# A change to a kernel

A Trainium2 kernel in raw Bass. Each change is traced through the code before it is run; then its result is given, and at the end why.

## The inputs

From the reference program:

~~~python
D_MODEL = 1024
BATCH = 1
SEQ = 512
DEPTH = 2
MLA_HEADS = 8
MLA_NOPE_DIM = 128
MLA_ROPE_DIM = 64
MLA_V_DIM = 128
MLA_Q_RANK = 384
MLA_KV_RANK = 256
ROPE_THETA = 10000.0
SWA_Q_HEADS = 16
SWA_KV_HEADS = 4
SWA_HEAD_DIM = 64
WINDOW = 128
REL_BUCKETS = 32
REL_MAX_DIST = 128
D_FF = 4 * D_MODEL
BLOCK = 128
LN_EPS = 1e-5
RMS_EPS = 1e-6
DEPTH_2 = 1
CHUNK = 64
Q_BLOCK = 128
EPS = 1e-6
MLSTM_HEADS = 4
MLSTM_HD = D_MODEL // MLSTM_HEADS
MLSTM_W = MLSTM_HEADS * MLSTM_HD
CONV_K = 4
DIFF_HEADS = 8
DIFF_HD = D_MODEL // (2 * DIFF_HEADS)
DIFF_W = DIFF_HEADS * 2 * DIFF_HD
RET_HEADS = 4
RET_HD = D_MODEL // RET_HEADS
RET_W = RET_HEADS * RET_HD
FFN_HIDDEN = -(-8 * D_MODEL // (3 * 256)) * 256
IN_SIZES = (MLSTM_W, MLSTM_W, MLSTM_W, MLSTM_W, MLSTM_HEADS, MLSTM_HEADS,
            DIFF_W, DIFF_W, DIFF_W,
            RET_W, RET_W, RET_W, RET_W,
            3 * D_MODEL)
N_IN = sum(IN_SIZES)
_drawn_inputs = setup_inputs
def setup_inputs(seed=0):
    out = dict(first_inputs(seed))
    for name, value in second_inputs(seed + 1).items():
        if name != "x":
            out[name + "_2"] = value
    return out
def setup_inputs(seed=0):
    import zlib
    import numpy as np
    out = dict(_drawn_inputs(seed))
    spreads = {}
    factors = {'mla_g_q': 8.0,
     'mla_g_kv': 8.0,
     'swa_sinks': 8.0,
     'rel_bias': 2.801,
     'diff_lambda_2': 4.661}
    for name, (base, spread) in spreads.items():
        noise = np.random.default_rng([zlib.crc32(name.encode()), seed]).standard_normal(out[name].shape)
        drawn = base * np.exp(spread * noise) if base else spread * noise
        out[name] = __import__('jax').numpy.asarray(drawn.astype(out[name].dtype))
    for name, factor in factors.items():
        out[name] = (out[name] * factor).astype(out[name].dtype)
    return out
~~~

## The kernel

This version passes the check below. Parts that the changes do not touch are left out, as marked.

~~~python
import numpy as np
from contextlib import ExitStack
P = 128
S = 512
T = S // P
D = 1024
KD = D // P
CH = 2048
MLA_HEADS, NOPE, ROPE, VDIM, QR, KVR = 8, 128, 64, 128, 384, 256
SWA_KV, SWA_DH, WINDOW, BUCKETS = 4, 64, 128, 32
SWA_G = 4
D_FF = 4 * D
# ... lines 13 to 15 left out
LN_EPS, RMS_EPS = 1e-5, 1e-6
MLA_SCALE = (NOPE + ROPE) ** -0.5
BIG = float(2.0 ** 100)
DIFF_SCALE = 64 ** -0.5
LAM_INIT = 0.2
# ... lines 21 to 27 stand in the diff
    ("ot", 0, 1, 2, 2, 0, 0),
    ("wo1", 4, 3, 2, 2, 2, 0),
    ("mlp1", 32, 8, 32, 0, 8, 16),
    ("pre", 0, 1, 2, 2, 0, 0),
# ... lines 32 to 34 left out
    ("ret", 16, 8, 32, 8, 4, 8),
# ... lines 36 to 43 left out
BASE, _at = {}, [0] * 6
for _name, *_n in PLAN:
    BASE[_name] = tuple(_at)
# ... lines 47 to 82 left out
class Tally:
    def __init__(self, sem):
        self.sem, self.base, self.k, self.i, self.per = sem, 0, 0, 0, 0
    def enter(self, i, per):
        self.base, self.k, self.i, self.per = self.base + self.k, 0, i, per
    def leave(self, n):
        assert self.k == self.per, (self.k, self.per)
        self.base, self.k, self.i, self.per = self.base + n * self.per, 0, 0, 0
# ... lines 91 to 96 left out
def build(nc, a, out):
# ... lines 98 to 100 left out
    ALU, ACT, AX = mybir.AluOpType, mybir.ActivationFunctionType, mybir.AxisListType
    ds = bass.ds
    ctx = ExitStack()
    def sb(name, shape, dt=F32):
        return ctx.enter_context(nc.sbuf_tensor(name, shape, dt))
    def sem(name):
        return ctx.enter_context(nc.semaphore(name))
    X = sb("X", [P, T, D])
    Y = sb("Y", [P, T, D])
    XH, XL = sb("XH", [P, KD, S], F32R), sb("XL", [P, KD, S], F32R)
    YH, YL = sb("YH", [P, KD, S], F32R), sb("YL", [P, KD, S], F32R)
    RAW = [sb(f"RAW{s}", [P, CH]) for s in range(2)]
    WH = [sb(f"WH{s}", [P, CH], F32R) for s in range(2)]
    WL = [sb(f"WL{s}", [P, CH], F32R) for s in range(2)]
    GB = sb("GB", [P, 2, D])
    ident, identR = sb("ident", [P, P]), sb("identR", [P, P], F32R)
    ones = sb("ones", [P, P])
    causalR, futureR = sb("causalR", [P, P], F32R), sb("futureR", [P, P], F32R)
# ... lines 119 to 123 left out
    scr = nc.dram_tensor("toeplitz", (16, P, 3 * P), F32, kind="Internal").ap()
    A = [ctx.enter_context(nc.psum_tensor(f"A{t}", [P, S], F32)) for t in range(4)]
    B = [ctx.enter_context(nc.psum_tensor(f"B{m}", [P, S], F32)) for m in range(2)]
    C = [ctx.enter_context(nc.psum_tensor(f"C{m}", [P, S], F32)) for m in range(2)]
    def cut(at, *shape):
        n = int(np.prod(shape))
        assert at + n <= 10240
        v = ar[:, at:at + n]
        if len(shape) == 2:
            v = v.rearrange("p (a b) -> p a b", a=shape[0])
        if len(shape) == 3:
            v = v.rearrange("p (a b c) -> p a b c", a=shape[0], b=shape[1])
        return v
    def grid(t, k, n, at=0):
        return t[:, at:at + k * n].rearrange("p (k n) -> p k n", k=k)
    def f32(ap):
        return ap.bitcast(F32)
    def tok(t):
        return slice(t * P, (t + 1) * P)
# ... lines 143 to 148 left out
    hi_ready, lo_ready = sem("hi_ready"), sem("lo_ready")
    chunk_done = sem("chunk_done")
    tok_done = sem("tok_done")
    feat_done = sem("feat_done")
    a_free = [sem(f"a_free{t}") for t in range(4)]
    b_free = [sem(f"b_free{m}") for m in range(2)]
    c_free = [sem(f"c_free{m}") for m in range(2)]
# ... lines 156 to 162 left out
    def s_(name):
        if name not in stage_sems:
            stage_sems[name] = sem(name)
        return stage_sems[name]
# ... lines 167 to 172 left out
    def norm(name, t):
        return T * NORMS.index(name) + t
    mlp_squared, mlp_hi, mlp_lo = sem("mlp_squared"), sem("mlp_hi"), sem("mlp_lo")
    def mlp_tile(name, n):
# ... lines 177 to 182 stand in the diff
    def eight_banks(a, b, c, a_first):
        four = [(A[t], a_free[t], a) for t in range(4)]
        rest = [(B[m], b_free[m], b // 2) for m in range(2)] + [(C[m], c_free[m], (c + 1 - m) // 2) for m in range(2)]
        return four + rest if a_first else rest + four
    def banks_of(name):
        phase, a, b, first = {"xt": ("xt", 0, 0, True), "ln0": ("wo0", 2, 0, False), "ln1": ("mlp0", 8, 32, False),
                              "ot": ("ot", 0, 0, True), "ln2": ("wo1", 2, 0, False), "pre": ("pre", 0, 0, False),
                              "yt": ("yt", 0, 0, True), "post": ("wout", 2, 0, False)}[name]
        _, ra, rb, n0, _, _ = BASE[phase]
# ... lines 192 to 196 left out
    def wait_tok(e, t, g, c):
        if t < 3:
            e.wait_ge(tok_done, 3 * g + t + 1)
        else:
            e.wait_ge(chunk_done, c + 1)
    def wait_feat(e, m, f, c):
        if m == 0:
            e.wait_ge(feat_done, f + 1)
        else:
            e.wait_ge(chunk_done, c + 1)
    cosT, sinT = xtmp[:, 0, :], xtmp[:, 1, :]
# ... lines 208 to 215 stand in the diff
    W_B, W_S, W_PT = cut(5120, 2, 4, 256), cut(7168, 2, 4, 256), cut(9216, 2, S)
    G_I, G_F, G_T, G_L = cut(0, S), cut(512, S), cut(1024, S), cut(1536, S)
    G_B, G_U, G_EM, G_0, G_M = cut(2048, S), cut(2560, S), cut(3072, S), cut(3584, S), cut(9232, S)
    L_Q, L_K, L_V, L_A = cut(0, 2, S), cut(1024, 2, S), cut(2048, T, 258), cut(3080, T, S)
    L_H, L_O, L_M = cut(5128, T, 256), cut(6152, T, 256), cut(7176, S)
    L_PRE, L_ACC, DECAY = cut(7688, 2, 516), cut(8720, S), cut(7176, 4, S)
    F_V, F_Q, F_K, F_A = cut(0, T, D), cut(4096, 2, S), cut(5120, 2, S), cut(6144, 2, S)
    F_P = [cut(7168, 2, S), GB[:, 0, :].rearrange("p (e n) -> p e n", e=2)]
    F_PT, F_H, ALIBI = cut(8192, T, S), xtmp[:, 0, :], xtmp[:, 1, :]
    F_O = GB[:, 1, :].rearrange("p (e n) -> p e n", e=2)
    DIFF_STEPS, HEADS = 32, 8
# ... lines 227 to 230 left out
    NM, SUM, RINV = 76, 84, 92
    W_MAX, W_NEG, W_SUM, W_ES, W_DEN, W_INV, NEGSINK, LAM = 100, 108, 116, 124, 132, 140, 148, 164
    NEGHALF, EPSILON = 168, 172
    U_COL, EM_COL, H_DEN, H_INV, H_SS, H_R, SLOPE = 192, 208, 224, 228, 232, 236, 240
    def stat(at, n=1):
        return st[:, at:at + n]
# ... lines 237 to 239 left out
    def _(sp):
        def load_x(t):
            sp.dma_start(X[:, t, :], a["x"][0, tok(t), :]).then_inc(x_in[t], 16)
        sp.dma_start(ident[:], a["c_ident"]).then_inc(ident_in, 16)
        def load(c, s, *pieces, more=None):
            if not isinstance(c, int) or c >= 2:
                sp.wait_ge(lo_ready, c - 1)
            for dst, src in pieces[:-1]:
                sp.dma_start(dst, src).then_inc(more or raw_more[s], 16)
            dst, src = pieces[-1]
            sp.dma_start(dst, src).then_inc(raw_in[s], 16)
        def rows(w):
            return w.rearrange("(k p) n -> p k n", p=P)
        def load_tokens(c0, w, halves=2):
# ... lines 254 to 266 left out
        for kh in range(2):
# ... lines 268 to 270 left out
        for kh in range(2):
            g, w, r0 = grid(RAW[kh], 4, 512), w_in[:, 4 * kh:4 * kh + 4, :], QR + KVR
            half = ROPE // 2
            load(2 + kh, slot(2 + kh),
                 (g[:, :, 256:320], w[:, :, r0:r0 + ROPE]), (g[:, :, 320:384], w[:, :, r0:r0 + ROPE]),
                 *[(g[:, :, 384 + half * q:384 + half * q + half],
                    w[:, :, r0 + half * (1 - q % 2):r0 + half * (1 - q % 2) + half]) for q in range(4)],
                 (g[:, :, 0:KVR], w[:, :, QR:QR + KVR]))
        c0 = BASE["pair"][0]
# ... lines 280 to 296 stand in the diff
        for j, src in enumerate((w_kv[:, :, 0:256], w_q[:, :, 0:256], w_kv[:, :, 256:512],
                                 w_q[:, :, 256:512], w_q[:, :, 512:768], w_q[:, :, 768:1024])):
            load(c0 + j, slot(c0 + j), (grid(RAW[slot(c0 + j)], 8, 256), src))
        load_tokens(BASE["wo1"][0], a["swa_w_o"][0])
        load_mlp(BASE["mlp1"][0], a["mlp_w_up"][1], a["mlp_w_down"][1])
        w = rows(a["w_in_2"][0])
        OFF = dict(mq=0, mk=D, mv=2 * D, mo=3 * D, gate_if=4 * D, dq=4 * D + 8, dk=5 * D + 8, dv=6 * D + 8,
                   rq=7 * D + 8, rk=8 * D + 8, rv=9 * D + 8, rg=10 * D + 8, gates=11 * D + 8)
        c0 = BASE["if"][0]
# ... lines 306 to 317 left out
        def load_mix(c0, n, w_o):
            for h in range(2):
                for kh in range(2):
                    c = c0 + 4 * h + kh
                    at = OFF["gates"] + n * D + 512 * h
# ... lines 323 to 331 left out
        c0 = BASE["diff"][0]
# ... lines 333 to 337 left out
        for n in range(2):
            c, at = c0 + HEADS + n, OFF["gates"] + D + 256 * n
            load(c, slot(c), (grid(RAW[slot(c)], 8, 256), w[:, :, at:at + 256]))
        c0, w_o = BASE["mix2"][0], rows(a["w_diff_out_2"][0])
        for n, (src, at) in enumerate(((w_o, 0), (w, OFF["gates"] + D + 512), (w_o, 512))):
# ... lines 343 to 346 left out
        c0, w_up, w_down = BASE["ffn"][0], rows(a["w_ffn_in_2"][0]), rows(a["w_ffn_out_2"][0])
# ... lines 348 to 364 left out
    def _(pe):
        def mm(dst, l, r, first, last):
            return nc.tensor.matmul(dst, l, r, start=first, stop=last)
        def mm3(dst, lh, ll, rh, rl, first, last):
            mm(dst, lh, rh, first, False)
            mm(dst, lh, rl, False, False)
            return mm(dst, ll, rh, False, last)
        def tokens(c, s, xh, xl, k0, nk, n, rnd, first=True, last=True, ready=None):
            pe.wait_ge(lo_ready, c + 1)
            wh, wl = grid(WH[s], nk, n), grid(WL[s], nk, n)
            for t in range(T):
                if first:
                    pe.wait_ge(a_free[t], rnd)
                for j in range(nk):
                    k = k0 + j
                    if ready and t == 0:
                        ready(k)
                    m = mm3(A[t][:, 0:n], xh[:, k, tok(t)], xl[:, k, tok(t)], wh[:, j, :], wl[:, j, :],
                            first and j == 0, last and j == nk - 1)
                if t == T - 1:
                    m.then_inc(chunk_done, 1)
                elif last:
                    m.then_inc(tok_done, 1)
        def tokens_full(c0, r0, xh, xl, ready=None):
# ... lines 389 to 392 left out
        def features(c, s, xh, xl, use, use1=None, ready=None):
            pe.wait_ge(lo_ready, c + 1)
            wh, wl = grid(WH[s], KD, 256), grid(WL[s], KD, 256)
# ... lines 396 to 408 left out
        def transposed_tiles(name, src, done):
            banks = banks_of(name)
# ... lines 411 to 421 left out
        def ready_of(name):
            banks = banks_of(name)
# ... lines 424 to 429 left out
        _, ra, rb, n0, _, _ = BASE["in"]
        for kh in range(2):
            tokens(kh, slot(kh), XH, XL, 4 * kh, 4, QR, ra, kh == 0, kh == 1, ready_of("xt"))
        for kh in range(2):
            c, s = 2 + kh, slot(2 + kh)
            pe.wait_ge(lo_ready, c + 1)
            wh, wl = grid(WH[s], 4, 512), grid(WL[s], 4, 512)
# ... lines 437 to 445 left out
            for m in range(2):
# ... lines 447 to 449 left out
                if m == 1:
                    r.then_inc(chunk_done, 1)
# ... lines 452 to 458 left out
        mm(C[(n0 + 1) % 2][0:16, 0:3 * P], RELB, ONEHOT, True, True).then_inc(s_("vec_t"), 1)
        for k in range(5):
            u = n0 + 2 + k
            pe.wait_ge(c_free[u % 2], u // 2)
            for t in range(T):
                pe.wait_ge(a_free[t], ra + (1 if k < 3 else 2))
                r = nc.tensor.transpose(C[u % 2][:, tok(t)], C_N[:, t, tok(k)], ident[:])
            r.then_inc(s_("in_t"), 1)
        c_all_free(pe, n0 + 7)
        pe.wait_ge(masks_done, 1)
# ... lines 469 to 526 stand in the diff
            c0, ra, rb, _, _, _ = BASE[name]
            with pe.Fori(0, 4) as i:
                c = c0 + 8 * i
                for j in range(4):
                    features(c + j, slot(c0 + j), XH, XL, rb // 2 + 4 * i + j, None, None if j else ready_of(before))
# ... lines 532 to 538 left out
        c0, ra, rb, n0, _, _ = BASE["swa"]
# ... lines 540 to 543 left out
        def query_part(p):
            g, m, half = 1 + p // 4, p // 2 % 2, p % 2
            c = c0 + 2 + g
            wh, wl = grid(WH[slot(c)], KD, 256), grid(WL[slot(c)], KD, 256)
            if p % 4 == 0:
                pe.wait_ge(lo_ready, c + 1)
# ... lines 550 to 555 left out
            if half:
                r.then_inc(chunk_done if m else feat_done, 1)
        def block_scores(j):
# ... lines 559 to 567 left out
            for q in range(2):
                for e in range(2):
                    rows = slice(64 * e, 64 * e + 64)
# ... lines 571 to 614 left out
        c0, _, rb, n0, _, _ = BASE["if"]
        s = slot(c0)
        pe.wait_ge(lo_ready, c0 + 1)
        wh, wl = grid(WH[s], KD, 256), grid(WL[s], KD, 256)
# ... lines 619 to 661 left out
        c0, ra, rb, n0, _, _ = BASE["ml"]
# ... lines 663 to 701 left out
        c0, ra, rb, n0, _, _ = BASE["ret"]
# ... lines 703 to 718 left out
        c0, ra, rb, n0, _, _ = BASE["diff"]
# ... lines 720 to 811 left out
        c0, ra, _, n0, _, _ = BASE["mix2"]
        for b in range(2):
            pe.wait_ge(c_free[b], (n0 - b) // 2)
# ... lines 815 to 818 left out
        for kh in range(2):
            tokens(c0 + 2 + kh, slot(c0 + 2 + kh), XH, XL, 4 * kh, 4, 512, ra + 1, kh == 0, kh == 1)
        for kh in range(2):
# ... lines 822 to 826 left out
        c, ra, rb, _, _, _ = BASE["ffn"]
        use, done = rb // 2, 0
        for n, tiles in enumerate((8, 8, 6)):
# ... lines 830 to 833 left out
            for h in range(2):
                for kh in range(2):
                    nk = min(4, tiles - 4 * kh)
                    pe.wait_ge(s_("ffn_y"), done - tiles + 4 * kh + nk)
# ... lines 838 to 840 left out
    def _(act):
        def split(c, per=0, i=0, more=None):
            if c >= CHUNKS:
                return
            s = slot(c)
            act.wait_ge(raw_in[s], 16 * (c // 2 + 1) + i * (16 * (per // 2)))
            if more is not None:
# ... lines 848 to 854 stand in the diff
        def hi_transposed(name, dst, g=None, b=None):
            for k, (bank, _, _) in enumerate(banks_of(name)):
                act.wait_ge(turned, turn(name, k + 1))
                if b is not None:
                    x = nc.scalar.activation(dst[:, k, :], bank[:], ACT.Identity, bias=vec[:, b + k:b + k + 1])
                else:
                    x = copy(dst[:, k, :], bank[:], 1.0 if g is None else vec[:, g + k:g + k + 1])
                x.then_inc(turned_hi, 1)
        act.wait_ge(ident_in, 16)
        copy(identR[:], ident[:]).then_inc(masks_done, 1)
# ... lines 865 to 867 left out
        split(2, more=16 * 6)
        act.wait_ge(s_("st_zero"), 1)
        def latents(n, wait, at, width):
            for t in range(T):
                wait(t)
                nc.scalar.activation(C_N[:, t, at:at + width], A[t][:, 0:width], ACT.Square, scale=width ** -0.5,
                                     accum_out=stat(SS + 4 * n + t)).then_inc(s_("in_ss"), 1)
            for t in range(T):
                act.wait_ge(s_("in_r"), 4 * n + t + 1)
                nc.scalar.activation(C_N[:, t, at:at + width], A[t][:, 0:width], ACT.Copy,
# ... lines 878 to 884 stand in the diff
        act.wait_ge(consts_done, 1)
        for k in range(5):
            act.wait_ge(s_("in_t"), k + 1)
            g = (GQ + k) if k < 3 else (GKV + k - 3)
# ... lines 889 to 927 stand in the diff
        def normalize(name, t):
            act.wait_ge(norm_root, norm(name, t + 1))
            nc.scalar.activation(Y[:, t, :], Y[:, t, :], ACT.Identity, scale=stat(RS + t),
                                 bias=stat(NMR + t)).then_inc(norm_scaled, 1)
        splits(BASE["wo0"][0] + 1, 3)
# ... lines 933 to 935 left out
        def mlp(name):
            c0, _, _, _, _, f0 = BASE[name]
            with act.Fori(0, 4) as i:
                for j in range(4):
                    split(c0 + j + 1, 8, i)
                    for m in range(2):
                        if m == 0:
                            act.wait_ge(feat_done, f0 + j + 1 + i * 4)
                        else:
                            act.wait_ge(chunk_done, c0 + j + 1 + i * 8)
                        nc.scalar.activation(R_T[:, m, :], B[m][:], ACT.Relu).then_inc(b_free[m], 1)
                        act.wait_ge(mlp_squared, mlp_tile(name, 0) + 8 * i + 2 * j + m + 1)
                        copy(YH[:, 2 * j + m, :], SQ_T[:, m, :]).then_inc(mlp_hi, 1)
# ... lines 949 to 954 left out
        c0, _, _, _, g0, f0 = BASE["swa"]
        split(c0 + 1)
        for m in range(2):
            wait_feat(act, m, f0, c0)
            copy(W_KG[0:64, 2 * m, :], B[m][0:64, :])
            copy(W_KG[64:128, 2 * m + 1, :], B[m][64:128, :]).then_inc(b_free[m], 1)
        split(c0 + 2)
        def query(g, m):
            act.wait_ge(feat_done, f0 + 2 + g) if m == 0 else act.wait_ge(chunk_done, c0 + (2 if g == 0 else 3 + g))
# ... lines 964 to 966 left out
        for t in range(T):
            wait_tok(act, t, g0, c0 + 2)
            copy(W_V[:, t, :], A[t][:, 0:256]).then_inc(a_free[t], 1)
        def block_exp(j):
            w, z = (2 * P if j % T else P), j % 2
            act.wait_ge(s_("swa_m"), j + 1)
            for h in range(4):
                nc.scalar.activation(W_S[:, z, h, 0:w], W_S[:, z, h, 0:w], ACT.Exp, bias=stat(W_NEG + 4 * z + h),
                                     accum_out=stat(W_SUM + 4 * z + h))
# ... lines 976 to 996 left out
        def mean_square(name, t):
            act.wait_ge(s_(name + "_x"), t + 1)
            nc.scalar.activation(Y[:, t, :], X[:, t, :], ACT.Square, scale=D ** -0.5,
                                 accum_out=stat(H_SS + t)).then_inc(s_(name + "_ss"), 1)
        def over_root(name, t):
            act.wait_ge(s_(name + "_r"), t + 1)
            copy(Y[:, t, :], X[:, t, :], stat(H_R + t)).then_inc(s_(name + "_n"), 1)
# ... lines 1004 to 1015 left out
        nc.scalar.activation(G_L, G_T, ACT.Exp, scale=-1.0).then_inc(s_("if_e"), 1)
        split(BASE["ml"][0] + 1)
        act.wait_ge(s_("if_e"), 1)
        nc.scalar.activation(G_L, G_L, ACT.Ln, bias=1.0).then_inc(s_("if_l"), 1)
        c0, ra, rb, n0, g0, f0 = BASE["ml"]
        def head_rms(name, i, inv):
            for t in range(T):
# ... lines 1023 to 1025 left out
                else:
                    act.wait_ge(s_(name + "_o"), T * i + t + 1)
                    copy(L_H[:, t, :], B[t % 2][:, 0:256]).then_inc(b_free[t % 2], 1)
                u = BASE[name][2] + 4 + t
                act.wait_ge(b_free[t % 2], u // 2 + 1 + i * 4)
                nc.scalar.activation(xtmp[:, t // 2, 256 * (t % 2):256 * (t % 2) + 256], L_H[:, t, :], ACT.Square, scale=256 ** -0.5,
                                     accum_out=stat(H_SS + t)).then_inc(s_(name + "_ss"), 1)
        def head_hi(name, i, n0):
            for m in range(2):
                act.wait_ge(s_(name + "_t"), 2 * i + m + 1)
                copy(YH[:, ds(i * 2 + m, 1), :].rearrange("p a n -> p (a n)"), C[(n0 + m) % 2][:]).then_inc(s_(name + "_hi"), 1)
        def head_tokens(i, func):
            for t in range(T):
                if t < 3:
                    act.wait_ge(tok_done, 3 * g0 + t + 1 + i * 3)
                else:
                    act.wait_ge(chunk_done, c0 + 4 + i * 4)
                copy(L_V[:, t, 0:256], A[t][:, 0:256])
# ... lines 1044 to 1050 stand in the diff
        def before_conv(i, j):
            for m in range(2):
                if m == 0:
                    act.wait_ge(feat_done, f0 + j + 1 + i * 2)
                else:
                    act.wait_ge(chunk_done, c0 + j + 1 + i * 4)
                copy(L_PRE[:, m, 3:3 + S], B[m][:]).then_inc(b_free[m], 1)
# ... lines 1058 to 1061 left out
        def mlstm_head(i, ahead):
# ... lines 1063 to 1067 left out
            for j in range(T):
                n = S - j * P
                act.wait_ge(s_("ml_w"), T * i + j + 1)
                nc.scalar.activation(L_A[:, j, 0:n], A[j][:, 0:n], ACT.Exp, scale=-1.0,
                                     bias=st[:, ds(i + (U_COL + 4 * j), 1)]).then_inc(a_free[j], 1)
# ... lines 1073 to 1083 left out
        nc.scalar.activation(G_EM, G_EM, ACT.Exp, scale=-1.0).then_inc(s_("if_g"), 1)
# ... lines 1085 to 1090 left out
        def mix(name, split_to):
            c0, _, _, _, g0, _ = BASE[name]
# ... lines 1093 to 1102 left out
        c0, ra, rb, n0, g0, f0 = BASE["ret"]
# ... lines 1104 to 1131 left out
        c0, _, _, _, g0, _ = BASE["dv"]
# ... lines 1133 to 1141 left out
        c0, ra, rb, n0, _, f0 = BASE["diff"]
# ... lines 1143 to 1202 left out
        c0, ra, _, _, g0, _ = BASE["mix2"]
# ... lines 1204 to 1216 left out
        c0, ra, _, _, g0, _ = BASE["wout"]
        def product_out(h, t):
            wait_tok(act, t, g0 + h, c0 + 2 * h + 1)
            nc.scalar.activation(SQUARES[:, t, 512 * h:512 * h + 512], A[t][:], ACT.Square, scale=D ** -0.5,
                                 accum_out=stat(SS + 4 * h + t))
            copy(Y[:, t, 512 * h:512 * h + 512], A[t][:]).then_inc(a_free[t], 1)
# ... lines 1223 to 1230 left out
        c, ra, rb, _, _, f0 = BASE["ffn"]
        use = rb // 2
        for n, tiles in enumerate((8, 8, 6)):
            with act.Fori(0, tiles // 2) as i:
                split(c + 1, 2, i)
                for m in range(2):
                    if m == 0:
                        act.wait_ge(feat_done, f0 + 1 + i * 2)
                    else:
                        act.wait_ge(chunk_done, c + 1 + i * 2)
                    nc.scalar.activation(SILU_T[:, m, :], B[m][:], ACT.Silu).then_inc(b_free[m], 1)
                split(c + 2, 2, i)
                for m in range(2):
                    act.wait_ge(b_free[m], use + 2 + i * 2)
                    copy(YH[:, ds(i * 2 + m, 1), :].rearrange("p a n -> p (a n)"), PROD_T[:, m, :]).then_inc(s_("ffn_hi"), 1)
# ... lines 1246 to 1249 left out
        for h in range(2):
            for t in range(T):
                act.wait_ge(a_free[t], ra + 5 + h)
                nc.scalar.activation(SQUARES[:, t, 512 * h:512 * h + 512], Y[:, t, 512 * h:512 * h + 512], ACT.Square,
                                     scale=D ** -0.5, accum_out=stat(SS + 4 * h + t)).then_inc(s_("fin_ss"), 1)
    @block.vector
    def _(dve):
        step = Tally(dve_step)
        tt, stt, ts = nc.vector.tensor_tensor, nc.vector.scalar_tensor_tensor, nc.vector.tensor_scalar
        def then(x):
            step.then(dve, x)
        def split(c, per=0, i=0):
            if c >= CHUNKS:
# ... lines 1263 to 1269 stand in the diff
                dve.wait_ge(turned_hi, turn(name, k + 1))
                if g is None and b is None:
                    x = tt(lo[:, k, :], bank[:], f32(hi[:, k, :]), ALU.subtract)
                else:
                    at, op = (g, ALU.mult) if b is None else (b, ALU.add)
                    x = stt(lo[:, k, :], bank[:], vec[:, at + k:at + k + 1], f32(hi[:, k, :]), op, ALU.subtract)
# ... lines 1276 to 1292 left out
        nc.vector.tensor_reduce(stat(LAM, 2), LAMP_T, AX.X, ALU.add).then_inc(s_("lam_dot"), 1)
# ... lines 1294 to 1296 left out
        _, _, rb, n0, _, _ = BASE["in"]
        for m, table in enumerate((cosT, sinT)):
            if m == 0:
                dve.wait_ge(s_("in_kv"), 5)
            else:
                dve.wait_ge(chunk_done, 4)
# ... lines 1303 to 1306 left out
        tt(M_KR, M_T[:, 0, :], M_T[:, 1, :], ALU.add).then_inc(s_("kr_ready"), 1)
        dve.wait_ge(s_("vec_t"), 2)
        then(nc.vector.tensor_copy(vec[:, 0:CONV], C[n0 % 2][:, 0:CONV]))
        nc.vector.tensor_copy(vec[:, CONV:CONV + 64], C[n0 % 2][:, P:P + 64]).then_inc(c_free[n0 % 2], 1)
        tt(HEADS_T, C[(n0 + 1) % 2][0:16, 0:3 * P], WINDOW_T, ALU.add).then_inc(c_free[(n0 + 1) % 2], 1)
        ts(vec[:, SUBLN:SUBLN + 1], vec[:, SUBLN:SUBLN + 1], 1.0 - LAM_INIT, None, ALU.mult).then_inc(consts_done, 1)
        for k in range(5):
            u = (n0 + 2 + k) % 2
            g = (GQ + k) if k < 3 else (GKV + k - 3)
# ... lines 1316 to 1364 stand in the diff
            then(half_moments(t, 1))
            nc.vector.bn_aggr(stat(MV + 2 * t, 2), stat(ST6 + 12 * t, 12)).then_inc(norm_stats, 1)
        def gain(ln, n, t):
            dve.wait_ge(norm_scaled, norm(ln, t + 1))
            if t == 0:
                dve.wait_ge(gb_in, 32 * n + 32)
            x = tt(Y[:, t, :], Y[:, t, :], GB[:, 0, :], ALU.mult)
            if n < 3:
                x.then_inc(s_(ln + "_g"), 1)
            else:
                then(x)
                tt(X[:, t, :], Y[:, t, :], GB[:, 1, :], ALU.add).then_inc(s_("pre_x"), 1)
# ... lines 1377 to 1382 left out
        def residual(name, ln, n):
            c0, ra, _, _, g0, _ = BASE[name]
            for h in range(2):
# ... lines 1386 to 1388 left out
                for t in range(T):
                    wait_tok(dve, t, g0 + h, c0 + 2 * h + 1)
                    stt(Y[:, t, 512 * h:512 * h + 512], X[:, t, 512 * h:512 * h + 512], ALPHA, A[t][:], ALU.mult, ALU.add).then_inc(a_free[t], 1)
# ... lines 1392 to 1399 left out
        def mlp(name, before, ln, n):
            c0, ra, rb, _, g0, f0 = BASE[name]
# ... lines 1402 to 1433 left out
        c0, ra, rb, n0, _, f0 = BASE["swa"]
# ... lines 1435 to 1490 left out
        c0, _, _, _, _, f0 = BASE["if"]
# ... lines 1492 to 1518 left out
        c0, ra, rb, n0, _, f0 = BASE["ml"]
# ... lines 1520 to 1555 left out
        for m, at in enumerate((U_COL, EM_COL)):
# ... lines 1557 to 1584 left out
        c0, ra, rb, n0, _, f0 = BASE["ret"]
# ... lines 1586 to 1611 left out
        c0 = BASE["dv"][0]
        for c in range(c0, c0 + 4):
            split(c + 1)
        c0, ra, rb, n0, _, f0 = BASE["diff"]
# ... lines 1616 to 1669 left out
        c0, ra, _, _, g0, _ = BASE["mix2"]
# ... lines 1671 to 1687 left out
        c0 = BASE["wout"][0]
# ... lines 1689 to 1699 left out
        c, ra, rb, _, g0, f0 = BASE["ffn"]
# ... lines 1701 to 1732 left out
        step = Tally(pool_step)
        tt, ts = nc.gpsimd.tensor_tensor, nc.gpsimd.tensor_scalar
# ... lines 1735 to 1738 left out
        for at, value in ((NEGHALF, -0.5), (EPSILON, RMS_EPS)):
# ... lines 1740 to 1756 left out
        for at, n in ((NG0, 0), (NG2, 2)):
# ... lines 1758 to 1763 left out
        for at, n, m, src in vectors:
# ... lines 1765 to 1847 left out
        ra = BASE["wout"][1]
# ... lines 1849 to 1872 left out
~~~

## The check

Each version is built for the chip and then run in the instruction-level simulator with its race detector on. The run must end, and the outputs must be finite and agree with the reference within bounds. A version can fail by a data race, a semaphore race, a deadlock, NaN or inf, wrong values, a read of memory that it has not written, or a refusal by the build. The simulator fills memory that was never written with NaN and refuses most reads of bytes that still belong to an earlier tile.

## Change 1, to the kernel above

~~~diff
--- before.py
+++ after.py
@@ -21,7 +21,7 @@
 PLAN = [
     ("xt", 0, 1, 2, 2, 0, 0),
     ("in", 4, 2, 2, 7, 1, 0),
-    ("pair", 8, 12, 32, 32, 4, 0),
+    ("pair", 8, 8, 0, 32, 0, 0),
     ("wo0", 4, 3, 2, 2, 2, 0),
     ("mlp0", 32, 9, 34, 2, 8, 16),
     ("swa", 6, 9, 4, 32, 1, 5),
@@ -177,6 +177,14 @@
         return (0 if name == "mlp0" else 32) + n
     def slot(c):
         return c % 2
+    def wait_unit(e, i, u):
+        if u in (5, 7):
+            e.wait_ge(chunk_done, BASE["pair"][0] + 2 * i + (1 if u == 5 else 2))
+        else:
+            e.wait_ge(s_("pair_f"), 6 * i + min(u, 5) + 1)
+    def columns(c):
+        p = c - BASE["pair"][0] if isinstance(c, int) else -1
+        return 4 * QR if isinstance(c, int) and c < 2 else 512 if 0 <= p < 8 and p % 2 else CH
     def c_all_free(pe, n):
         pe.wait_ge(c_free[0], (n + 1) // 2)
         pe.wait_ge(c_free[1], n // 2)
@@ -208,8 +216,12 @@
     RELB, ONEHOT, WINDOW_T, HEADS_T = (ar[0:32, 4300:4316], ar[0:32, 4320:4704], ar[0:16, 4704:5088], Y[0:16, T - 1, 0:3 * P])
     CAUSAL_T, FUTURE_T, SINK_T, LAMB_T = cut(5500, P), cut(5628, P), cut(5760, 16), cut(5780, 4, 64)
     ROWS_T, LAMP_T = cut(4000, 2, P), cut(6040, 2, 64)
-    M_QN, M_KN, M_QR, M_V = cut(0, 2, S), cut(1024, 2, S), cut(2048, S), cut(2560, T, 256)
-    M_P, M_PT, M_T, M_KR = cut(3584, 2, 1280), cut(6144, T, S), cut(8192, 2, S), cut(9216, S)
+    M_QN, M_KN = [cut(1024 * z, 2, S) for z in range(2)], [cut(2048 + 1024 * z, 2, S) for z in range(2)]
+    M_QR, M_P = [cut(4096 + 512 * z, S) for z in range(2)], [cut(5120 + 1024 * z, 2, S) for z in range(2)]
+    M_V = [Y[:, z, :].rearrange("p (t n) -> p t n", t=T) for z in range(2)]
+    M_PT = Y[:, 2, :].rearrange("p (h n) -> p h n", h=2)
+    M_T, M_KR = cut(8192, 2, S), cut(9216, S)
+    PAIRS, PAIR_STEPS, PAIR_UNITS = 4, 16, 8
     C_N = cut(0, T, QR + KVR)
     R_T, SQ_T = cut(0, 2, S), cut(1024, 2, S)
     W_V, W_Q, W_KG = cut(0, T, 256), cut(1024, 2, 2, S), cut(3072, SWA_KV, S)
@@ -280,17 +292,17 @@
         w_uv = a["mla_w_uv"][0].rearrange("(k p) h v -> p k (h v)", p=P)
         w_uk = a["mla_w_uk"][0].rearrange("(k p) h v -> p k (h v)", p=P)
         w_uq = a["mla_w_uq"][0].rearrange("(k p) h v -> p k (h v)", p=P)
-        with sp.Fori(0, 4) as i:
+        with sp.Fori(0, PAIRS) as i:
             s = slot(c0)
-            load(c0 + 2 * i, s, (grid(RAW[s], 2, 256), w_uv[:, :, ds(i * 256, 256)]))
-            s = slot(c0 + 1)
             g, hw, half = grid(RAW[s], 3, 512), NOPE + ROPE, ROPE // 2
-            load(c0 + 1 + 2 * i, s,
+            load(c0 + 2 * i, s,
                  *[(g[:, :, 128 * h:128 * h + 128], w_uq[:, :, ds(i * (2 * hw) + hw * h, NOPE)]) for h in range(2)],
                  *[(g[:, :, 256 + 64 * h:256 + 64 * h + 64], w_uq[:, :, ds(i * (2 * hw) + hw * h + NOPE, ROPE)]) for h in range(2)],
                  *[(g[:, :, 384 + 64 * h + half * q:384 + 64 * h + half * q + half],
                     w_uq[:, :, ds(i * (2 * hw) + hw * h + NOPE + half * (1 - q), half)]) for h in range(2) for q in range(2)],
                  (grid(RAW[s], 2, 256, 1536), w_uk[:, :, ds(i * 256, 256)]))
+            s = slot(c0 + 1)
+            load(c0 + 1 + 2 * i, s, (grid(RAW[s], 2, 256), w_uv[:, :, ds(i * 256, 256)]))
         load_tokens(BASE["wo0"][0], a["mla_w_o"][0])
         load_mlp(BASE["mlp0"][0], a["mlp_w_up"][0], a["mlp_w_down"][0])
         c0, w_kv, w_q = BASE["swa"][0], rows(a["kv_w_shared"]), rows(a["swa_w_q"][0])
@@ -469,58 +481,83 @@
         pe.wait_ge(consts_done, 1)
         c0, ra, rb, n0, _, _ = BASE["pair"]
         pe.wait_ge(s_("kr_ready"), 1)
-        with pe.Fori(0, 4) as i:
-            c = c0 + 2 * i
-            tokens(c, slot(c0), YH, YL, 3, 2, 256, ra + 3 * i)
-            s = slot(c0 + 1)
-            pe.wait_ge(lo_ready, c + 2)
-            qh, ql = grid(WH[s], 3, 512), grid(WL[s], 3, 512)
-            kh, kl = grid(WH[s], 2, 256, 1536), grid(WL[s], 2, 256, 1536)
-            for u, (wh, wl, at, x0, nk) in enumerate((
-                    (qh, ql, 0, 0, 3), (qh, ql, 128, 0, 3), (kh, kl, 0, 3, 2), (kh, kl, 128, 3, 2),
-                    (qh, ql, 256, 0, 3), (qh, ql, 384, 0, 3))):
-                b = u % 2
-                pe.wait_ge(b_free[b], (rb + u) // 2 + 4 * i)
+        for m in range(2):
+            pe.wait_ge(b_free[m], rb // 2)
+        def pair_unit(i, u):
+            c = c0 + 2 * i + (1 if u >= 6 else 0)
+            sl = slot(c)
+            if u in (0, 6):
+                pe.wait_ge(lo_ready, c + 1)
+            pe.wait_ge(s_("pair_u"), PAIR_UNITS * i + u)
+            if u >= 6:
+                wh, wl = grid(WH[sl], 2, 256), grid(WL[sl], 2, 256)
+                for x in range(2):
+                    t = 2 * (u - 6) + x
+                    for k in range(2):
+                        r = mm3(B[0][:, 256 * x:256 * x + 256], YH[:, 3 + k, tok(t)], YL[:, 3 + k, tok(t)],
+                                wh[:, k, :], wl[:, k, :], k == 0, k == 1)
+            else:
+                keys = u in (2, 3)
+                nk, x0 = (2, 3) if keys else (3, 0)
+                at = P * (u - 2) if keys else P * (u if u < 2 else u - 2)
+                wh, wl = (grid(w[sl], 2, 256, 1536) if keys else grid(w[sl], 3, 512) for w in (WH, WL))
                 for k in range(nk):
-                    r = mm3(B[b][:], wh[:, k, at:at + P], wl[:, k, at:at + P], YH[:, x0 + k, :], YL[:, x0 + k, :], k == 0, k == nk - 1)
-                r.then_inc(chunk_done if u == 5 else s_("pair_f"), 1)
-            for b in range(2):
-                pe.wait_ge(b_free[b], rb // 2 + 4 * i + 2)
-            def without_position(h, q):
-                n = (q + 1) * P
-                pe.wait_ge(a_free[q], ra + 3 * i + 1 + h)
-                mm(A[q][:, 0:n], M_QN[:, h, tok(q)], M_KN[:, h, 0:n], True, False)
-                mm(A[q][:, n - P:n], identR[:], causalR[:], False, False)
-            def with_position(h, q):
-                n, rows = (q + 1) * P, slice(64 * h, 64 * h + 64)
-                mm(A[q][:, 0:n], M_QR[rows, tok(q)], M_KR[rows, 0:n], False, True).then_inc(s_("pair_s"), 1)
-            for q in range(T):
-                without_position(0, q)
-            pe.wait_ge(s_("qr_ready"), i + 1)
-            for q in range(T):
-                with_position(0, q)
-            for q in range(T):
-                without_position(1, q)
-                with_position(1, q)
+                    r = mm3(B[0][:], wh[:, k, at:at + P], wl[:, k, at:at + P], YH[:, x0 + k, :], YL[:, x0 + k, :], k == 0, k == nk - 1)
+            r.then_inc(chunk_done if u in (5, 7) else s_("pair_f"), 1)
+        def pair_scores(j):
+            i, q, z = j // T, j % T, (j // T) % 2
+            n = (q + 1) * P
+            if q == 0:
+                pe.wait_ge(s_("pair_u"), PAIR_UNITS * i + 6)
+                pe.wait_ge(s_("qr_ready"), i + 1)
+            banks = [2 * (j % 2) + h for h in range(2)]
             for h in range(2):
-                for q in range(T):
-                    u = n0 + 4 * h + q
-                    pe.wait_ge(c_free[u % 2], u // 2 + 4 * i)
-                    pe.wait_ge(s_("pair_p"), 8 * i + 4 * h + q + 1)
-                    for k in range(q + 1):
-                        at = q * (q + 1) // 2 * P + k * P
-                        r = nc.tensor.transpose(C[u % 2][:, tok(k)], M_P[:, h, at:at + P], ident[:])
-                    r.then_inc(s_("pair_t"), 1)
-                for b in range(2):
-                    pe.wait_ge(c_free[b], (n0 + 4 * h + 4 + 1 - b) // 2 + 4 * i)
-                pe.wait_ge(b_free[h], rb // 2 + 4 * i + 3)
-                for k in range(T):
-                    r = mm(B[h][:, k * P:S], M_V[:, k, tok(h)], M_PT[:, k, k * P:S], k == 0, k == T - 1)
-                r.then_inc(s_("pair_o"), 1)
+                pe.wait_ge(a_free[banks[h]], ra + j // 2)
+                mm(A[banks[h]][:, 0:n], M_QN[z][:, h, tok(q)], M_KN[z][:, h, 0:n], True, False)
+                mm(A[banks[h]][:, n - P:n], identR[:], causalR[:], False, False)
+            for h in range(2):
+                rows = slice(64 * h, 64 * h + 64)
+                mm(A[banks[h]][:, 0:n], M_QR[z][rows, tok(q)], M_KR[rows, 0:n], False, True).then_inc(s_("pair_s"), 1)
+        def pair_weights(j):
+            q = j % T
+            for h in range(2):
+                u = n0 + 2 * j + h
+                pe.wait_ge(c_free[u % 2], u // 2)
+                pe.wait_ge(s_("pair_p"), 2 * j + h + 1)
+                for k in range(q + 1):
+                    r = nc.tensor.transpose(C[u % 2][:, tok(k)], M_P[j % 2][:, h, tok(k)], ident[:])
+                r.then_inc(s_("pair_t"), 1)
+        def pair_values(j):
+            i, q = j // T, j % T
+            if q == 0:
+                pe.wait_ge(s_("pair_u"), PAIR_UNITS * (i + 1))
+            pe.wait_ge(s_("pair_lo"), j)
+            for h in range(2):
+                u = n0 + 2 * j + h
+                pe.wait_ge(c_free[u % 2], u // 2 + 1)
+                for k in range(q + 1):
+                    r = mm(B[1][:, tok(h)], M_V[i % 2][:, k, tok(h)], M_PT[:, h, tok(k)], k == 0, k == q)
+            r.then_inc(s_("pair_o"), 1)
+        for u in range(PAIR_UNITS):
+            pair_unit(0, u)
+        for x in range(2):
+            pair_scores(x)
+            for u in (2 * x, 2 * x + 1):
+                pair_unit(1, u)
+        for j in range(PAIR_STEPS):
+            pair_weights(j)
+            if j + 2 < PAIR_STEPS:
+                pair_scores(j + 2)
+            i, u = (j + 6) // T, 2 * ((j + 2) % T)
+            if i < PAIRS:
+                pair_unit(i, u)
+            pair_values(j)
+            if i < PAIRS:
+                pair_unit(i, u + 1)
+        pe.wait_ge(s_("pair_lo"), PAIR_STEPS)
         def b_all_free(n):
             pe.wait_ge(b_free[0], (n + 1) // 2)
             pe.wait_ge(b_free[1], n // 2)
-        b_all_free(BASE["wo0"][2])
         tokens_full(BASE["wo0"][0], BASE["wo0"][1], XH, XL)
         transposed_tiles("ln0", Y, lambda t: (s_("ln0_g"), t + 1))
         def mlp(name, before):
@@ -848,7 +885,7 @@
                 act.wait_ge(raw_more[s], more)
             if c >= 2:
                 act.wait_ge(chunk_done, c - 1 + i * per)
-            n = 4 * QR if c < 2 else CH
+            n = columns(c)
             nc.scalar.activation(WH[s][:, 0:n], RAW[s][:, 0:n], ACT.Copy).then_inc(hi_ready, 1)
         def copy(dst, src, scale=1.0):
             return nc.scalar.activation(dst, src, ACT.Copy, scale=scale)
@@ -878,7 +915,7 @@
                                      scale=stat(RS + 4 * n + t)).then_inc(a_free[t], 1)
         latents(0, lambda t: wait_tok(act, t, 0, 1), 0, QR)
         split(3, more=16 * 6)
-        split(4)
+        split(4, more=16 * 6 + 128)
         act.wait_ge(s_("lam_dot"), 1)
         nc.scalar.activation(stat(LAM, 2), stat(LAM, 2), ACT.Exp).then_inc(s_("lam_exp"), 1)
         latents(1, lambda t: act.wait_ge(s_("in_kv"), t + 1), QR, KVR)
@@ -889,39 +926,52 @@
             nc.scalar.activation(YH[:, k, :], C[(BASE["in"][3] + 2 + k) % 2][:], ACT.Copy,
                                  scale=vec[:, g:g + 1]).then_inc(s_("in_hi"), 1)
         c0, ra, rb, n0, g0, _ = BASE["pair"]
-        def pair(i, ahead):
-            for t in range(T):
-                if t < 3:
-                    act.wait_ge(tok_done, 3 * g0 + t + 1 + i * 3)
-                else:
-                    act.wait_ge(chunk_done, c0 + 1 + i * 2)
-                copy(M_V[:, t, :], A[t][:, 0:256]).then_inc(a_free[t], 1)
-            split(c0 + 2, 2, i)
-            act.wait_ge(s_("pair_f"), 5 * i + 1)
-            copy(M_QN[:, 0, :], B[0][:]).then_inc(b_free[0], 1)
-            act.wait_ge(s_("pair_f"), 5 * i + 3)
-            copy(M_KN[:, 0, :], B[0][:], MLA_SCALE).then_inc(b_free[0], 1)
+        def pair_unit(i, u):
+            wait_unit(act, i, u)
+            if u == 6:
+                x = copy(M_V[i % 2][:, 0:2, :], B[0][:].rearrange("p (t n) -> p t n", t=2))
+            else:
+                x = copy((M_QN, M_KN)[u // 2][i % 2][:, 0, :], B[0][:], 1.0 if u == 0 else MLA_SCALE)
+            x.then_inc(s_("pair_u"), 1)
+        def pair_exp(j):
+            q = j % T
+            n = (q + 1) * P
             for h in range(2):
-                for q in range(T):
-                    n, at = (q + 1) * P, q * (q + 1) // 2 * P
-                    act.wait_ge(s_("pair_m"), 8 * i + 4 * h + q + 1)
-                    nc.scalar.activation(M_P[:, h, at:at + n], A[q][:, 0:n], ACT.Exp, bias=stat(NM + 4 * h + q),
-                                         accum_out=stat(SUM + 4 * h + q)).then_inc(a_free[q], 1)
-            for h in range(2):
-                for q in range(T):
-                    u = (n0 + 4 * h + q) % 2
-                    act.wait_ge(s_("pair_t"), 8 * i + 4 * h + q + 1)
-                    copy(M_PT[:, 0:q + 1, tok(q)], C[u][:, 0:(q + 1) * P].rearrange("p (k n) -> p k n", n=P)).then_inc(c_free[u], 1)
-                if h == 0 and ahead:
-                    split(c0 + 3, 2, i, more=16 * 6 + 256 + i * 128)
-                elif h == 0:
-                    split(BASE["wo0"][0] + 1)
-                act.wait_ge(s_("pair_o"), 2 * i + h + 1)
-                copy(XH[:, ds(i * 2 + h, 1), :].rearrange("p a n -> p (a n)"), B[h][:]).then_inc(s_("pair_hi"), 1)
-        split(c0 + 1, more=16 * 6 + 128)
-        with act.Fori(0, 3) as i:
-            pair(i, True)
-        pair(3, False)
+                if j >= 2:
+                    act.wait_ge(s_("pair_t"), 2 * (j - 2) + h + 1)
+                act.wait_ge(s_("pair_m"), 2 * j + h + 1)
+                nc.scalar.activation(M_P[j % 2][:, h, 0:n], A[2 * (j % 2) + h][:, 0:n], ACT.Exp, bias=stat(NM + 4 * h + q),
+                                     accum_out=stat(SUM + 4 * h + q)).then_inc(a_free[2 * (j % 2) + h], 1)
+        def pair_weights(j):
+            u, n = n0 + 2 * j, (j % T + 1) * P
+            act.wait_ge(s_("pair_t"), 2 * j + 1)
+            copy(M_PT[:, 0, 0:n], C[u % 2][:, 0:n]).then_inc(c_free[u % 2], 1)
+        def pair_hi(j):
+            i, q = j // T, j % T
+            act.wait_ge(s_("pair_o"), j + 1)
+            copy(XH[:, 2 * i:2 * i + 2, tok(q)], B[1][:, 0:256].rearrange("p (h n) -> p h n", h=2)).then_inc(s_("pair_hi"), 1)
+        pair_unit(0, 0)
+        split(c0 + 1)
+        pair_unit(0, 2)
+        pair_unit(0, 6)
+        split(c0 + 2, more=16 * 6 + 256)
+        pair_exp(0)
+        pair_unit(1, 0)
+        split(c0 + 3)
+        pair_exp(1)
+        pair_unit(1, 2)
+        for j in range(PAIR_STEPS):
+            i, u = (j + 6) // T, 2 * ((j + 2) % T)
+            pair_weights(j)
+            if j + 2 < PAIR_STEPS:
+                pair_exp(j + 2)
+            if i < PAIRS and u != 4:
+                pair_unit(i, u)
+            pair_hi(j)
+            if j in (1, 5):
+                split(c0 + 4 + j // 2, more=16 * 6 + 384 + 128 * (j // T))
+            elif j in (2, 6, 9, 10):
+                split(c0 + (5 + (j // T) * 2 if j < 9 else j - 1))
         def splits(c0, n):
             for c in range(c0, c0 + n):
                 split(c + 1)
@@ -1044,7 +1094,7 @@
                 nc.scalar.activation(L_O[:, t, :], A[t][:, 256:512], func).then_inc(a_free[t], 1)
         def pairs_in(name, kh):
             s = slot(BASE[name][0] + 2 + kh)
-            return 16 * (6 + (32 if s == slot(BASE["pair"][0] + 1) else 0) + (4 if name == "ret" else 0))
+            return 16 * (6 + (32 if s == slot(BASE["pair"][0]) else 0) + (4 if name == "ret" else 0))
         def split_pair(name, kh, i, ahead):
             split(c0 + 2 + kh + (4 if ahead else 0), 4, i, more=pairs_in(name, kh) + 16 + (16 if ahead else 0) + i * 16)
         act.wait_ge(s_("ml_zero"), 1)
@@ -1263,7 +1313,7 @@
                 return
             s = slot(c)
             dve.wait_ge(hi_ready, c + 1 + i * per)
-            n = 4 * QR if c < 2 else CH
+            n = columns(c)
             tt(WL[s][:, 0:n], RAW[s][:, 0:n], f32(WH[s][:, 0:n]), ALU.subtract).then_inc(lo_ready, 1)
         def lo_transposed(name, hi, lo, g=None, b=None):
             for k, (bank, free, _) in enumerate(banks_of(name)):
@@ -1316,49 +1366,68 @@
             dve.wait_ge(s_("in_hi"), k + 1)
             stt(YL[:, k, :], C[u][:], vec[:, g:g + 1], f32(YH[:, k, :]), ALU.mult, ALU.subtract).then_inc(c_free[u], 1)
         c0, ra, rb, n0, _, _ = BASE["pair"]
-        def pair(i, ahead):
-            split(c0 + 2, 2, i)
-            dve.wait_ge(s_("pair_f"), 5 * i + 2)
-            nc.vector.tensor_copy(M_QN[:, 1, :], B[1][:]).then_inc(b_free[1], 1)
-            dve.wait_ge(s_("pair_f"), 5 * i + 4)
-            ts(M_KN[:, 1, :], B[1][:], MLA_SCALE, None, ALU.mult).then_inc(b_free[1], 1)
-            dve.wait_ge(s_("pair_f"), 5 * i + 5)
-            tt(M_T[:, 0, :], B[0][:], cosT, ALU.mult).then_inc(b_free[0], 1)
-            dve.wait_ge(chunk_done, c0 + 2 + 2 * i)
-            tt(M_T[:, 1, :], B[1][:], sinT, ALU.mult).then_inc(b_free[1], 1)
-            for m in range(2):
-                dve.wait_ge(b_free[m], rb // 2 + 3 + 4 * i)
-            tt(M_QR, M_T[:, 0, :], M_T[:, 1, :], ALU.add).then_inc(s_("qr_ready"), 1)
-            def row_max(h, q):
-                dve.wait_ge(s_("pair_s"), 8 * i + 4 * h + q + 1)
-                nc.vector.tensor_reduce(stat(NM + 4 * h + q), A[q][:, 0:(q + 1) * P], AX.X, ALU.max,
+        def pair_unit(i, u):
+            wait_unit(dve, i, u)
+            if u == 7:
+                x = nc.vector.tensor_copy(M_V[i % 2][:, 2:4, :], B[0][:].rearrange("p (t n) -> p t n", t=2))
+            elif u == 1:
+                x = nc.vector.tensor_copy(M_QN[i % 2][:, 1, :], B[0][:])
+            elif u == 3:
+                x = ts(M_KN[i % 2][:, 1, :], B[0][:], MLA_SCALE, None, ALU.mult)
+            else:
+                x = tt(M_T[:, u - 4, :], B[0][:], (cosT, sinT)[u - 4], ALU.mult)
+            x.then_inc(s_("pair_u"), 1)
+            if u == 5:
+                dve.wait_ge(s_("pair_u"), PAIR_UNITS * i + 6)
+                tt(M_QR[i % 2], M_T[:, 0, :], M_T[:, 1, :], ALU.add).then_inc(s_("qr_ready"), 1)
+        def pair_max(j):
+            q = j % T
+            for h in range(2):
+                dve.wait_ge(s_("pair_s"), 2 * j + h + 1)
+                nc.vector.tensor_reduce(stat(NM + 4 * h + q), A[2 * (j % 2) + h][:, 0:(q + 1) * P], AX.X, ALU.max,
                                         negate=True).then_inc(s_("pair_m"), 1)
-            def normalized(h, q):
-                n, at = (q + 1) * P, q * (q + 1) // 2 * P
-                dve.wait_ge(a_free[q], ra + 2 + h + 3 * i)
+        def pair_normal(j):
+            q = j % T
+            n = (q + 1) * P
+            for h in range(2):
+                dve.wait_ge(a_free[2 * (j % 2) + h], ra + j // 2 + 1)
                 then(nc.vector.reciprocal(stat(RINV + 4 * h + q), stat(SUM + 4 * h + q)))
-                ts(M_P[:, h, at:at + n], M_P[:, h, at:at + n], stat(RINV + 4 * h + q), None, ALU.mult).then_inc(s_("pair_p"), 1)
-            for q in range(T):
-                row_max(0, q)
-            for q in range(T):
-                normalized(0, q)
-                row_max(1, q)
-            for q in range(T):
-                normalized(1, q)
-            if ahead:
-                split(c0 + 3, 2, i)
-            else:
-                split(BASE["wo0"][0] + 1)
-            for h in range(2):
-                dve.wait_ge(s_("pair_hi"), 2 * i + h + 1)
-                tt(XL[:, ds(i * 2 + h, 1), :].rearrange("p a n -> p (a n)"), B[h][:],
-                   f32(XH[:, ds(i * 2 + h, 1), :]).rearrange("p a n -> p (a n)"), ALU.subtract).then_inc(b_free[h], 1)
+                ts(M_P[j % 2][:, h, 0:n], M_P[j % 2][:, h, 0:n], stat(RINV + 4 * h + q), None, ALU.mult).then_inc(s_("pair_p"), 1)
+        def pair_weights(j):
+            u, n = n0 + 2 * j + 1, (j % T + 1) * P
+            dve.wait_ge(s_("pair_t"), 2 * j + 2)
+            nc.vector.tensor_copy(M_PT[:, 1, 0:n], C[u % 2][:, 0:n]).then_inc(c_free[u % 2], 1)
+        def pair_lo(j):
+            i, q = j // T, j % T
+            dve.wait_ge(s_("pair_hi"), j + 1)
+            tt(XL[:, 2 * i:2 * i + 2, tok(q)], B[1][:, 0:256].rearrange("p (h n) -> p h n", h=2),
+               f32(XH[:, 2 * i:2 * i + 2, tok(q)]), ALU.subtract).then_inc(s_("pair_lo"), 1)
         split(c0 + 1)
-        with dve.Fori(0, 3) as i:
-            step.enter(i, 8)
-            pair(i, True)
-        step.leave(3)
-        pair(3, False)
+        for u in (1, 3, 4, 5, 7):
+            pair_unit(0, u)
+        split(c0 + 2)
+        pair_max(0)
+        pair_unit(1, 1)
+        split(c0 + 3)
+        pair_max(1)
+        pair_unit(1, 3)
+        pair_normal(0)
+        for j in range(PAIR_STEPS):
+            i, u = (j + 6) // T, 2 * ((j + 2) % T)
+            if j + 1 < PAIR_STEPS:
+                pair_normal(j + 1)
+            pair_weights(j)
+            if j + 2 < PAIR_STEPS:
+                pair_max(j + 2)
+            if i < PAIRS and u == 4:
+                pair_unit(i, u)
+            pair_lo(j)
+            if i < PAIRS:
+                pair_unit(i, u + 1)
+            if j in (1, 5):
+                split(c0 + 4 + j // 2)
+            elif j in (2, 6, 9, 10):
+                split(c0 + (5 + (j // T) * 2 if j < 9 else j - 1))
         def half_moments(t, h):
             return nc.vector.bn_stats(stat(ST6 + 12 * t + 6 * h, 6), Y[:, t, 512 * h:512 * h + 512])
         def moments(ln, t):
~~~

### Trace

1. Hunks in order.
 - PLAN: the pair row becomes 8 chunks, 8 A uses, 0 B, 32 C, 0 token groups.
 - `wait_unit` and `columns` are new.
 - `M_*` buffers are relaid: M_QN, M_KN, M_QR, M_P doubled in `ar`; M_V in Y[:,0..1]; M_PT in Y[:,2].
 - SP: the chunk order is swapped (q/uk in the even chunk, uv in the odd one).
 - PE: 8 units per pair in B[0], 16 unrolled steps with scores in A, transposes in C, values in B[1]; `b_all_free` is replaced by `pair_lo`.
 - ACT `split` uses `columns`; `split(4, more=…)`; the pair body is rewritten.
 - `pairs_in` names the other slot.
 - DVE: `split` uses `columns`; the pair body is rewritten without `step.enter/leave`.

2. BASE. xt (0,1,2,2,0,0) plus in (4,2,2,7,1,0) gives pair c0=4, ra=3, rb=4, n0=9, g0=1. wo0 then has c0=12, ra=11, rb=4, n0=41, g0=1. A: each bank serves j of one parity, 8 steps, and `pair_exp` increments `a_free[2*(j%2)+h]`, so 3+8=11. C: 16*2=32 uses. No pair line increments `b_free` or `tok_done`, matching the zeros. rb fell by 32, so bank parity holds. Counts agree.

3. Loads. c0=4 is slot 0. The even chunk has 2+2+4 pieces on `raw_more[0]` and one on `raw_in[0]`, so 128 per pair above chunk 2's 96. ACT waits 96+128 (chunk 4), 96+256 (6), 96+384 (8, j=1), 96+512 (10, j=5). All exact. Over four pairs 32 increments of 16 land on slot 0, which `pairs_in` now selects. The odd chunk has one piece of 512 columns; `columns` gives 512 for p=1,3,5,7, and grid(WH,2,256) reads 512. Even chunks fill 1536+512=2048. For c=2,3 p is negative, giving CH; for c=12,13 p=8,9, also CH. Closed.

4. Split schedule. ACT and DVE both split 5, 6, 7, then at j=1: 8; j=2: c0+5=9; j=5: 10; j=6: c0+7=11; j=9: 12; j=10: 13. The later `splits(BASE["wo0"][0] + 1, 3)` starts at 14. Each ACT split waits `chunk_done` c-1: split(8) at j=1 needs 7, which is unit (1,5), issued by PE at j=0; split(9) at j=2 needs 8, unit (1,7), issued at j=1; split(13) at j=10 needs 12, unit (3,7), at j=9. PE needs `lo_ready` 9 for unit (2,0) at j=2, supplied at j=1. No cycle here.

5. Unit counters. `pair_f` is raised by units 0,1,2,3,4,6: six per pair; `6*i+min(u,5)+1` gives 1..5 and 6. Units 5 and 7 raise `chunk_done` to c0+2i+1 and +2. Could `pair_u`, raised by ACT and DVE, be met by the wrong increment? PE waits `pair_u >= 8*i+u` before unit u, and each increment follows its unit, so increments come one at a time in total order. That same wait protects B[0]. ACT takes 0,2,6 and DVE 1,3,4,5,7: all eight are covered.

6. Prologue by hand.
 - PE runs units (0,0..7), scores(0), (1,0), (1,1), scores(1), (1,2), (1,3).
 - ACT: (0,0), split 5, (0,2), (0,6), split 6, exp(0), (1,0), split 7, exp(1), (1,2).
 - DVE: split 5, 1, 3, 4, 5, 7, split 6, max(0), (1,1), split 7, max(1), (1,3), normal(0).
 - DVE split 5 waits ACT's split 5, after (0,0): open. Unit (1,0) needs `lo_ready` 7 from split 6, before max(0): open. scores(0) needs `pair_u` 6 and `qr_ready` 1, both from unit 5. No loop.

7. Loop j=0: the extra unit is i=1, u=4. PE: weights(0), scores(2), (1,4), values(0), (1,5). ACT: weights(0), exp(2), hi(0). DVE: normal(1), weights(0), max(2), (1,4), lo(0), (1,5). normal(1) needs exp(1), before the loop; exp(2) needs max(2), which needs scores(2), which precedes any wait on lo. Closed. At j=1: (1,6) by ACT before hi(1), (1,7) by DVE after lo(1), the same order as PE. At j=6: (3,0), (3,1). At j=9: (3,6), (3,7). From j=10, i=4 stops units. j=15: weights, values, hi, lo; then PE waits `pair_lo` 16. scores(12) at j=10 needs `pair_u` 30 from j=8. No deadlock.

8. Banks. C: u=9+2j+h, so h=0 is C[1] for ACT and h=1 is C[0] for DVE. At j=0 PE waits c_free[1]>=4 and c_free[0]>=5, the uses among u=0..8; values waits 5 and 6, the M_PT copies. A: scores(2) waits a_free[0]>=4, after exp(0), which follows max(0). B[1]: values(j) waits `pair_lo >= j`, hi waits `pair_o`, lo waits `pair_hi`, so PE, ACT and DVE alternate. Two groups share B[0] or B[1] one after the other; the Trainium skill's PSUM page says `first_mm` clears bits, not data, and each group has ended before the next start. No partial sum is lost.

9. M_PT is single. Can weights(j+1) overwrite it under values(j)? ACT's hi(j) waits `pair_o` j+1 first; DVE's lo(j) waits for that hi. Safe. M_P[j%2]: exp(j+2) waits `pair_t` 2j+h+1, after the transposes. SUM and RINV return after four steps, ordered through `pair_p` and `pair_t`.

10. Double buffers. Unit (2,0) at j=2 rewrites M_QN[0]; scores(3), its last reader, was at j=1 on PE before it. Unit (2,6) at j=5 rewrites M_V[0]; values(3) was at j=3. M_QR[0] is rewritten after unit (2,5) at j=4. M_T is read by the M_QR add; unit 4 of the next pair comes after PE waited `qr_ready` at q==0. The DVE page of the Trainium skill warns that a same-engine read-after-write needs a semaphore: the add waits `pair_u >= 8*i+6`, raised by both products' units. Closed.

11. Values. Units 0,1 read q at 0,128; 2,3 uk at 0,128; 4,5 rope at 256,384. B[0] of unit 6 holds tokens 0,1 by 256 columns, copied to M_V[:,0:2]; unit 7 the rest. values multiplies keys-by-v with keys-by-q for k<=q and fills v by q in XH[:,2i+h,tok(q)]. Only written parts of M_PT and M_P are read. Scaling is kept on the keys.

12. Memory reuse. M_QR[0] (4096..4608) covers ROWS_T, RELB and part of ONEHOT; M_QR[1] covers WINDOW_T. DVE waited `vec_t` 2, and its own read of WINDOW_T raised a `c_free` that PE waited for in `c_all_free` before the pair units DVE waits on. M_P (5120..7168) covers CAUSAL_T to LAMP_T; the old M_P and M_PT covered these too, and PE waits `masks_done` and `consts_done` before any score. M_V and M_PT avoid HEADS_T in Y[:,3]. Early Y users and the swa loads in left-out lines cannot be seen. Later Y writes in wo0 follow tok_done after values(15). M_V and M_PT are fp32 views, like C_N, transposed with the fp32 `ident`, so types match.

13. Removed waits: `b_all_free` went with the uses that raised `b_free`; `pair_lo` 16 covers XH, XL and B[1]. Tally without `enter` stays straight-line, as the old last pair was.

14. No fault was found. The riskiest new access is the single M_PT in Y; hi's `pair_o` wait closes it. The remaining risk lies in left-out lines that may use Y or wait on pair semaphores. The forecast is a pass.

Verdict before the run: it passes the check (chance of passing: 86 in 100).

### Result

The version passed the check. It also gave the right result on a Trainium2 chip.

## Why change 1 passed

A near version deadlocked:

~~~text
DeadlockException: Deadlock detected!
simulate(): machine quiescent with 35 timeline(s) still parked — deadlock:
  core 0 I-1067: parked on SemWait { wait: SyncWait { sync_type: semaphore, id: 105, ant_name: Some("lo_ready"), wait_mode: sem_ge_imm, wait_value: Some(7), wait_reg: None }, receive_overhead_ns: 12 }
  core 0 I-11096: parked on SemWait { wait: SyncWait { sync_type: semaphore, id: 104, ant_name: Some("hi_ready"), wait_mode: sem_ge_imm, wait_value: Some(7), wait_reg: None }, receive_overhead_ns: 7 }
[cut]
~~~

From that version to this one:

~~~diff
--- before.py
+++ after.py
@@ -178,4 +178,9 @@
     def slot(c):
         return c % 2
+    def wait_unit(e, i, u):
+        if u in (5, 7):
+            e.wait_ge(chunk_done, BASE["pair"][0] + 2 * i + (1 if u == 5 else 2))
+        else:
+            e.wait_ge(s_("pair_f"), 6 * i + min(u, 5) + 1)
     def columns(c):
         p = c - BASE["pair"][0] if isinstance(c, int) else -1
@@ -499,5 +504,5 @@
                 for k in range(nk):
                     r = mm3(B[0][:], wh[:, k, at:at + P], wl[:, k, at:at + P], YH[:, x0 + k, :], YL[:, x0 + k, :], k == 0, k == nk - 1)
-            r.then_inc(s_("pair_f"), 1)
+            r.then_inc(chunk_done if u in (5, 7) else s_("pair_f"), 1)
         def pair_scores(j):
             i, q, z = j // T, j % T, (j // T) % 2
@@ -923,5 +928,5 @@
         c0, ra, rb, n0, g0, _ = BASE["pair"]
         def pair_unit(i, u):
-            act.wait_ge(s_("pair_f"), PAIR_UNITS * i + u + 1)
+            wait_unit(act, i, u)
             if u == 6:
                 x = copy(M_V[i % 2][:, 0:2, :], B[0][:].rearrange("p (t n) -> p t n", t=2))
@@ -1363,5 +1368,5 @@
         c0, ra, rb, n0, _, _ = BASE["pair"]
         def pair_unit(i, u):
-            dve.wait_ge(s_("pair_f"), PAIR_UNITS * i + u + 1)
+            wait_unit(dve, i, u)
             if u == 7:
                 x = nc.vector.tensor_copy(M_V[i % 2][:, 2:4, :], B[0][:].rearrange("p (t n) -> p t n", t=2))
~~~

The chunk count is where this could most easily break. ACT's `split(c)` refills a weight slot only after `act.wait_ge(chunk_done, c - 1 + i * per)`, so each pair must raise `chunk_done` twice. The line that does it is `r.then_inc(chunk_done if u in (5, 7) else s_("pair_f"), 1)`: unit 5 is the last reader of the even chunk, unit 7 of the odd one. `wait_unit` follows the same division: `pair_f` counts six units a pair, `chunk_done` two.

The near version raised `pair_f` for all eight units. `chunk_done` was then 4 at the start of the pair stage, and nothing in that stage raised it. ACT's `split(c0 + 2, ...)`, chunk 6, waits for 5, so `hi_ready` never reaches 7. The message shows a wait for `hi_ready` 7, which is DVE's split of chunk 6. It also shows one for `lo_ready` 7, which PE's unit (1,0) and SP's load of chunk 8 both make; the message does not say which of them I-1067 is. ACT's own `chunk_done` wait is not in the lines printed, so that link comes from the code. The deciding rule, that a wait needs enough increments of its own semaphore, is in the code.

The trace in hindsight. The forecast was right. Steps 4 and 5 decided it: the `chunk_done` targets match units 5 and 7, and `pair_f` counts six a pair. Step 4 did not write out split(6), which needs 5 from unit (0,5), the near version's stall.
Step 12, "covers ROWS_T": ROWS_T is 4000 to 4256 and `M_QR[0]` starts at 4096, so only 4096 to 4256 is covered. Step 12, "M_V and M_PT are fp32 views, like C_N, transposed with the fp32 `ident`": the transpose reads `M_P`; `M_V` and `M_PT` are matmul operands.
Step 12's early users of Y and step 14's remaining risk rested on left-out lines; the pass settles them for the simulator, and the chip run gave the right result.

To carry over. When weight chunks are regrouped into finer units, check that the last reader of each chunk still raises the semaphore on which the slot's refill waits, and that consumers' targets on both counters follow the same division.
